# Two-layer conditioned transformer with window attention, latent attention and routed experts

A Trainium2 kernel in raw Bass, and a series of changes to it. Each change is traced through the code, then its result is given.

Each engine runs its own instruction stream inside one `nc.Block()`, and named semaphores are the only order between the streams. A conditioning stage first computes `mod_d` in 24 row chunks that pass through two `adaw` slots, two banks of `PS` and two `adar` slots. Each of the two layers then projects its tokens, attends in pairs of token tiles, merges the two attention outputs through a gate, normalises, routes, and runs 16 experts whose rows are gathered from `x1_d` and added into `z_d` by the gpsimd engine. Both layers use the same semaphores: `Sems` adds layer 0's totals to every count of layer 1. Loops are traced with `Fori`, where the index is a register, and some iterations are peeled with a Python integer index so that a first wait can be left out.

## The inputs

The reference program's inputs, by name, type and shape:

~~~text
x: float32 [1, 1024, 1024]
c: float32 [1, 1024]
ctx: float32 [1, 256, 1024]
c_ctx: float32 [1024]
w_ada: float32 [2, 1024, 6144]
b_ada: float32 [2, 6144]
w_in: float32 [2, 1024, 3488]
attn_sink: float32 [2, 8]
mla_q_norm: float32 [2, 384]
mla_kv_norm: float32 [2, 256]
w_uq: float32 [2, 384, 768]
w_ukv: float32 [2, 256, 1024]
w_oa: float32 [2, 512, 1024]
w_ob: float32 [2, 512, 1024]
w_out: float32 [2, 1024, 1024]
ln1_g: float32 [2, 1024]
ln1_b: float32 [2, 1024]
w_router: float32 [2, 1024, 16]
w_exp_gate: float32 [2, 16, 1024, 1024]
w_exp_up: float32 [2, 16, 1024, 1024]
w_exp_down: float32 [2, 16, 1024, 1024]
ln2_g: float32 [2, 1024]
ln2_b: float32 [2, 1024]
~~~

## The kernel

This version passes the check below. Parts that the changes do not touch are left out, as marked.

~~~python
from contextlib import ExitStack
import concourse.bass as bass
import numpy as np
from concourse import mybir
F32 = mybir.dt.float32
U32 = mybir.dt.uint32
ALU = mybir.AluOpType
ACT = mybir.ActivationFunctionType
AX = mybir.AxisListType
P = 128
D = 1024
KD = D // P
CTX, SEQ = 256, 1024
TOK = CTX + SEQ
TC, TT = CTX // P, TOK // P
DEPTH = 2
GRID_W = 64
WH, WKV, WD = 8, 2, 64
MH, NOPE, ROPE, MV = 8, 64, 32, 64
QR, KVR = 384, 256
MQ = NOPE + ROPE
E, FF = 16, 1024
CAP_L, CAP_C = 2 * SEQ // E, 2 * CTX // E
THETA = 10000.0
LN_EPS, RMS_EPS, NEG = 1e-5, 1e-6, -1e30
ALPHA = float((2 * DEPTH) ** 0.25)
WSCALE = float(WD ** -0.5)
MSCALE = float(MQ ** -0.5)
C_KA, C_CKV, C_KR, C_QA, C_CQ, C_G = 0, 256, 512, 544, 1056, 1440
NPJ = C_G
def ds(i, n):
    return slice(i, i + n) if isinstance(i, int) else bass.ds(i, n)
class Sems:
    def __init__(self, sems, before=None):
        self.sems, self.before = sems, before or {}
    def __getitem__(self, name):
        return self.sems[name]
    def __call__(self, name, n):
        return self.sems[name], n + self.before.get(name, 0)
# ... lines 40 to 60 left out
def build(nc, a, out):
    with ExitStack() as ctx:
        def dram(name, shape):
            return nc.dram_tensor(name, shape, F32, kind="Internal").ap()
# ... lines 65 to 71 left out
        WORDS = 53200
        arena = ctx.enter_context(nc.sbuf_tensor("arena", [P, WORDS], F32))
        PS = ctx.enter_context(nc.psum_tensor("PS", [P, 8, 512], F32))
# ... lines 75 to 90 left out
        R = 512
        RING, SLOT = 12, KD * 256
        O = R + RING * SLOT
# ... lines 94 to 116 left out
        V = at(O + 10240, TT, MH * MV)
# ... lines 118 to 122 left out
        PM = at(R + 10240, 1280)
        PW = at(R + 11520, 640)
        PTM = at(R + 12160, 10, P)
        PTW = at(R + 13440, 5, P)
# ... lines 127 to 163 left out
        Y = at(O + 16128, D)
# ... lines 165 to 171 left out
        TL = [list(range(TT)), list(range(TC, TT))]
        NT = [len(t) for t in TL]
        NPAIR = [n // 2 for n in NT]
        CH = [[(0, 256), (256, 512), (768, 512)], [(256, 512), (768, 512)]]
        NCH = [len(c) for c in CH]
        NN = [CAP_L + CAP_C, CAP_L]
        def sems(names):
            return {n: ctx.enter_context(nc.semaphore(n)) for n in names}
        G = Sems(sems("const_in cond_in cT silc ada_in0 ada_in1 ada rowc mod_st modr_in modT modT_cp mod1 bars".split()))
        counts = layer_counts(TT, NCH[0], 32 + 4 * 80, 1)
        own = sems(counts)
        L = [Sems(own), Sems(own, counts)]
        block = ctx.enter_context(nc.Block())
        def x_rows(l, t):
            if l:
                return xs_d[ds(t * P, P), :]
            if isinstance(t, int) and t < TC:
                return a["ctx"][0, t * P:(t + 1) * P, :]
            return a["x"][0, ds((t - TC) * P, P), :]
        def tiles(eng, body, first=0):
            for t in range(first, TC):
                body(t, t, False)
            with eng.Fori(TC, TT - 1) as t:
                body(t, t, False)
            body(TT - 1, TT - 1, True)
        def kind(t):
            return 1 if isinstance(t, int) and t < TC else 0
        def mod_bc(l, v, part):
            r = (v * 6 + part) * KD
            return mod_d[l, r:r + KD, :].rearrange("(o k) p -> o (k p)", o=1).to_broadcast([P, D])
        def pairs(eng, l, body):
            if l == 0:
                body(0, 0, None)
                with eng.Fori(0, 4) as i:
                    body(i + 1, TC + i * 2, i)
            else:
                with eng.Fori(0, 4) as i:
                    body(i, TC + i * 2, i)
        UN = [(n // 16, (n % 16) // 2, n % 2) for n in range(32)]
        def nchunks(k, full):
            return (3, 2)[k] if full else 1
        def chunk_count(n, full):
            return sum(nchunks(UN[m][2], full) for m in range(n))
        def chunks_before(l, p, lp):
            if lp is None:
                return 0
            return p * chunk_count(32, True) if l else (p - 1) * chunk_count(32, True) + chunk_count(32, False)
        def peeled(eng, n, body):
            body(0)
            with eng.Fori(1, n) as i:
                body(i)
        def with_first(eng, body):
            body(0, False)
            with eng.Fori(1, E - 1) as e:
                body(e, False)
            body(E - 1, True)
        @block.sync
        def _(sp):
            def ld(dst, src, sem):
                sp.dma_start(dst, src).then_inc(sem, 16)
            ld(ident, a["ident"], G["const_in"])
            ld(crow[0:8, :], a["c"].rearrange("b (k p) -> (b k) p", p=P), G["cond_in"])
            ld(crow[8:16, :], a["c_ctx"].rearrange("(k p) -> k p", p=P), G["cond_in"])
            for l in range(DEPTH):
                with nc.allow_non_contiguous_dma(reason="five short columns"):
                    ld(gcol[:, l, 0:2], a["mla_kv_norm"][l].rearrange("(k p) -> p k", p=P), G["const_in"])
                    ld(gcol[:, l, 2:5], a["mla_q_norm"][l].rearrange("(k p) -> p k", p=P), G["const_in"])
                ld(sinks[:, l, 0, :], a["attn_sink"][l:l + 1, :].to_broadcast([P, WH]), G["const_in"])
            for l in range(DEPTH):
                def chunk(i, l=l):
                    for u in range(2):
                        j = l * 12 + i * 2 + u
                        if not isinstance(j, int) or j >= 2:
                            sp.wait_ge(G["ada"], j - 1)
                        cols = ds((i * 2 + u) * 512, 512)
                        ld(adaw[:, u], a["w_ada"][l].rearrange("(k p) n -> p k n", p=P)[:, :, cols], G[f"ada_in{u}"])
                        ld(adab[0:1, u, :], a["b_ada"][l:l + 1, cols], G[f"ada_in{u}"])
                peeled(sp, 6, chunk)
            sp.wait_ge(G["mod_st"], 16 * 12 * DEPTH)
            for l in range(DEPTH):
                ld(mrow[0:96, l, :], mod_d[l], G["modr_in"])
            for l in range(DEPTH):
                s = L[l]
                if l:
                    sp.wait_ge(*L[l - 1]("yt", 8 * E))
                    sp.wait_ge(*L[l - 1]("g2", NT[l - 1]))
                w = a["w_in"][l].rearrange("(k p) n -> p k n", p=P)
# ... lines 259 to 280 left out
                    sp.wait_ge(*s("qW_cp", t + 1))
                    ld(qW_d[ds(t, 1)].rearrange("o p n -> (o p) n"), qWs.rearrange("p a b -> p (a b)"), s["qW_st"])
                    sp.wait_ge(*s("qM_cp", 2 * t + 2))
                    ld(qM_d[ds(t, 1)].rearrange("o p n -> (o p) n"), qMs[0:MQ].rearrange("p a b -> p (a b)"), s["qM_st"])
                tiles(sp, step)
                sp.wait_ge(*s("qM_st", 16 * TT))
                sp.wait_ge(*s("qW_st", 16 * TT))
                for u in range(2):
                    ld(mask[:, u, :], a["wmask"], s["m_in"])
                sp.wait_ge(*s("m_in", 32))
                def pair(p, t0, lp):
                    for u in range(2):
                        if not (isinstance(p, int) and p == 0):
                            sp.wait_ge(*s("sM", p * 16 - 8 + 8 * u))
                            sp.wait_ge(*s("sW", p * 16 - 8 + 8 * u))
                            sp.wait_ge(*s("mxW", p * 16 - 8 + 8 * u))
                        ld(qMt[0:MQ, u].rearrange("p a b -> p (a b)"), qM_d[ds(t0 + u, 1)].rearrange("o p n -> (o p) n"), s[f"q_in{u}"])
                        ld(qWt[:, u].rearrange("p a b -> p (a b)"), qW_d[ds(t0 + u, 1)].rearrange("o p n -> (o p) n"), s[f"q_in{u}"])
                        if lp is None:
                            ld(mask[:, u, 256:384], a["edge"][0, 0], s[f"q_in{u}"])
                        elif u == 0:
                            ld(mask[:, 0, 256:384], a["edge"][0, ds(lp, 1)].rearrange("o p n -> (o p) n"), s[f"q_in{u}"])
                        else:
                            ld(mask[:, 1, 512:640], a["edge"][1, ds(lp, 1)].rearrange("o p n -> (o p) n"), s[f"q_in{u}"])
                pairs(sp, l, pair)
                sp.wait_ge(*s("pv", 32 * NPAIR[l]))
                for ci, (c0, cn) in enumerate(CH[l]):
                    ld(hTr[:, :, c0:c0 + cn], hT_d[:, :, c0:c0 + cn], s[f"hT_in{ci}"])
                def weights(i):
                    for u in range(2):
                        f = i * 2 + u
                        if not isinstance(i, int):
                            sp.wait_ge(*s("g", (f - 1) * NCH[l]))
                        wg = w[:, :, C_G:C_G + 2 * D].rearrange("p k (g n) -> p k g n", g=2)
                        ld(mwt[:, u, 0:8, :], wg[:, :, 0, ds(f * P, P)], s[f"mw_in{u}"])
                        ld(mwt[:, u, 8:16, :], wg[:, :, 1, ds(f * P, P)], s[f"mw_in{u}"])
                        ld(mwt[:, u, 16:20, :], a["w_oa"][l].rearrange("(k p) n -> p k n", p=P)[:, :, ds(f * P, P)], s[f"mw_in{u}"])
                        ld(mwt[:, u, 20:24, :], a["w_ob"][l].rearrange("(k p) n -> p k n", p=P)[:, :, ds(f * P, P)], s[f"mw_in{u}"])
                peeled(sp, 4, weights)
                ld(w_o, a["w_out"][l].rearrange("(k p) n -> p k n", p=P), s["wo_in"])
                sp.wait_ge(*s("mrg", 8 * NCH[l]))
                ld(gb1[:, 0, :], a["ln1_g"][l:l + 1, :].to_broadcast([P, D]), s["lnc_in"])
                ld(gb1[:, 1, :], a["ln1_b"][l:l + 1, :].to_broadcast([P, D]), s["lnc_in"])
                for v in range(2):
                    ld(m2b[:, v, :], mod_bc(l, v, 2), s["lnc_in"])
                ld(wrt, a["w_router"][l].rearrange("(k p) e -> p k e", p=P), s["lnc_in"])
                for v in range(2):
                    ld(m5b[:, v, :], mod_bc(l, v, 5), s["m5_in"])
# ... lines 329 to 342 left out
                def experts(e):
                    first = isinstance(e, int)
                    for c in range(RING):
                        if first:
                            if c == 0:
                                sp.wait_ge(*s("mrg", 8 * NCH[l]))
                            if c == 7:
                                sp.wait_ge(*s("y", NT[l]))
# ... lines 351 to 367 left out
                for u in range(2):
                    ld(z2[:, u, :], z_d[(t0 + u) * P:(t0 + u + 1) * P, :], s[f"z_in{u}"])
                with sp.Fori(0, NPAIR[l] - 1) as i:
                    for u in range(2):
                        sp.wait_ge(*s("n2", i * 2 + u + 1))
                        ld(z2[:, u, :], z_d[ds((i * 2 + u + 2 + t0) * P, P), :], s[f"z_in{u}"])
        @block.tensor
        def _(pe):
            def mms(o, pairs_, start=True, stop=True):
                n = len(pairs_)
                for i, (lt, rh) in enumerate(pairs_):
                    m = pe.matmul(o, lt, rh, start=start and i == 0, stop=stop and i == n - 1)
                return m
            def tr(o, i):
                return pe.transpose(o, i, ident)
            pe.wait_ge(G["const_in"], 16 * 7)
            pe.wait_ge(G["cond_in"], 32)
            pe.matmul(PS[:, 7, 0:16], crow[0:16, :], ident[0:16, 0:16], start=True, stop=True).then_inc(G["cT"], 1)
            pe.wait_ge(G["silc"], 2)
            for l in range(DEPTH):
                def chunk(i, l=l):
                    for u in range(2):
                        j = l * 12 + i * 2 + u
                        pe.wait_ge(G[f"ada_in{u}"], (l * 6 + i + 1) * 32)
                        if not isinstance(j, int) or j >= 2:
                            pe.wait_ge(G["rowc"], j - 1)
                        mms(PS[0:2, u, :], [(silc[:, :, k], adaw[:, u, k, :]) for k in range(KD)], stop=False)
                        pe.matmul(PS[0:2, u, :], ones1[0:1, :], adab[0:1, u, :], start=False, stop=True).then_inc(G["ada"], 1)
                peeled(pe, 6, chunk)
            pe.wait_ge(G["modr_in"], 32)
            for l in range(DEPTH):
                m = pe.matmul(PS[:, 2, l * 96:(l + 1) * 96], mrow[0:96, l, :], ident[0:96, 0:96], start=True, stop=True)
            m.then_inc(G["modT"], 1)
            for l in range(DEPTH):
                s = L[l]
                def x_transposes(t):
                    pe.wait_ge(*s("x_in", (t + 1) * 16))
                    for c in range(2):
                        for k in range(4):
                            m = tr(PS[:, 4 + c, k * P:(k + 1) * P], xb[:, (c * 4 + k) * P:(c * 4 + k + 1) * P])
                        m.then_inc(s["xT"], 1)
# ... lines 409 to 491 left out
                            def bank0():
                                m = pe.matmul(PS[:, 3, 0:256], q, kz[:, 0:256], start=True, stop=True)
                                if full:
                                    m = pe.matmul(PS[:, 3, 256:512], q, kz[:, ds((lp * 2 + u + 1) * P, 256)], start=True, stop=True)
                                return m
# ... lines 497 to 501 left out
                            def g(i=i, f=f):
                                if i == 0:
                                    head()
                                m = f()
                                if i == len(parts) - 1:
                                    m.then_inc(s["sW" if k else "sM"], 1)
# ... lines 508 to 570 left out
                with pe.Fori(1, 4) as i:
                    for u in range(2):
                        merge_block(i, u)
                pe.wait_ge(*s("mrg", 8 * NCH[l]))
                pe.wait_ge(*s("wo_in", 16))
                pe.wait_ge(*s("lnc_in", 16 * 5))
# ... lines 577 to 621 left out
                N = NN[l]
                def xg_transposes(e):
# ... lines 624 to 628 left out
                    for c in range(2):
                        for k in range(4):
                            m = tr(PS[:, c, k * P:(k + 1) * P], xg[:, (c * 4 + k) * P:(c * 4 + k + 1) * P])
                        if l or c == 0:
                            m.then_inc(s["xgT"], 1)
                    if l == 0:
                        for k in range(KD):
                            m = pe.matmul(PS[:, 2, k * 32:(k + 1) * 32], xgc[0:CAP_C, k * P:(k + 1) * P], ident[0:CAP_C, 0:CAP_C], start=True, stop=True)
                        m.then_inc(s["xgT"], 1)
                def expert(e, last):
                    pe.wait_ge(*s("xa", e + 1))
                    pe.wait_ge(*s("xd", e + 1))
                    for f in range(KD):
                        if f % 2 == 0:
                            pe.wait_ge(*s(f"ring{f // 2}", (e + 1) * 32))
                        if not (isinstance(e, int) and e == 0 and f < 2):
                            pe.wait_ge(*s("act", e * 8 + f - 1))
                        for h in range(2):
                            m = mms(PS[:, 3 + f % 2, h * N:(h + 1) * N],
                                    [(ring[:, (f // 2) * 2 + h, k, (f % 2) * P:(f % 2 + 1) * P], xgT[:, k, 0:N]) for k in range(KD)])
                        m.then_inc(s["au"], 1)
                    for d in range(KD):
                        if d % 2 == 0:
                            pe.wait_ge(*s(f"ring{4 + d // 2}", (e + 1) * 16))
                        if d == 0:
                            pe.wait_ge(*s("act", (e + 1) * 8))
                        if not (isinstance(e, int) and e == 0 and d < 2):
                            pe.wait_ge(*s("yc_d" if d % 2 else "yc_a", e * 4 + d // 2))
                        mms(PS[:, 5 + d % 2, 0:N], [(ring[:, 8 + d // 2, k, (d % 2) * P:(d % 2 + 1) * P], actT[:, k, 0:N]) for k in range(KD)]).then_inc(s["yt"], 1)
                    pe.wait_ge(*s("yc_a", e * 4 + 4))
                    pe.wait_ge(*s("yc_d", e * 4 + 4))
                    if not (isinstance(e, int) and e == 0):
                        pe.wait_ge(*s("ylat", 2 * e))
                        if l == 0:
                            pe.wait_ge(*s("yctx", 2 * e))
                    for r in range(2):
                        for j in range(4):
                            m = tr(PS[:, (7, 0)[r], j * P:(j + 1) * P], yT[:, r * 4 + j, 0:P])
                        if l == 0:
                            for j in range(4):
                                m = pe.matmul(PS[0:CAP_C, 1 + r, j * P:(j + 1) * P], yT[:, r * 4 + j, P:P + CAP_C], ident, start=True, stop=True)
                        m.then_inc(s["bk"], 1)
                    if not last:
                        xg_transposes(e + 1)
# ... lines 673 to 676 left out
        def _(act):
            A = act.activation
            act.wait_ge(G["cT"], 1)
            A(silc.rearrange("p v k -> p (v k)"), PS[:, 7, 0:16], ACT.Silu).then_inc(G["silc"], 1)
            act.wait_ge(G["modT"], 1)
            A(arena[:, 128:320], PS[:, 2, 0:192], ACT.Copy).then_inc(G["modT_cp"], 1)
            for l in range(DEPTH):
# ... lines 684 to 733 left out
                def pair(p, t0, lp):
                    full = lp is not None
                    ch0 = chunks_before(l, p, lp)
                    def expo(n):
                        u, h, k = UN[n]
                        cnt = p * 16 + n // 2
                        act.wait_ge(*s("mxW" if k else "mxM", cnt + 1))
                        if k == 0:
                            nk = 1280 if full else 256
                            if n >= 2 or not (isinstance(p, int) and p == 0):
                                act.wait_ge(*s("tr", ch0 + chunk_count(n - 1, full) if n >= 2 else ch0))
                            src = PS[:, 0:3, :].rearrange("p b n -> p (b n)")[:, 0:nk]
                            A(PM[:, 0:nk], src, ACT.Exp, scale=MSCALE, bias=stat[:, 32 + u * 8 + h:33 + u * 8 + h],
                              accum_out=stat[:, 64 + u * 8 + h:65 + u * 8 + h]).then_inc(s["pM"], 1)
                        else:
                            nk = 640 if full else 256
                            A(PW[:, 0:nk], PW[:, 0:nk], ACT.Exp, bias=stat[:, 48 + u * 8 + h:49 + u * 8 + h],
                              accum_out=stat[:, 80 + u * 8 + h:81 + u * 8 + h]).then_inc(s["pW"], 1)
                    def copy_chunk(n, c):
                        u, h, k = UN[n]
                        nkt = ((10, 5)[k]) if full else 2
                        dst = (PTM, PTW)[k]
                        a0, a1 = c * 4, min(c * 4 + 4, nkt)
                        act.wait_ge(*s("tr", ch0 + chunk_count(n, full) + c + 1))
                        A(dst[:, a0:a1, :].rearrange("p a b -> p (a b)"), PS[:, 5, 0:(a1 - a0) * P], ACT.Copy).then_inc(s["pt"], 1)
                    expo(0)
                    for n in range(32):
                        u, h, k = UN[n]
                        copy_chunk(n, 0)
                        if n < 31:
                            expo(n + 1)
                        if full:
                            copy_chunk(n, 1 if k else 2)
                        if n == 16 or n == 31:
                            fu = 0 if n == 16 else 1
                            act.wait_ge(*s("es", p * 2 + fu + 1))
                            A(stat[:, 16:24], stat[:, 8:16], ACT.Exp).then_inc(s["tot"], 1)
                        if n == 18 or n == 31:
                            fu = 0 if n == 18 else 1
                            for kk in range(2):
                                act.wait_ge(*s("fT", (p * 2 + fu) * 2 + kk + 1))
                                dst = (obT, oaT)[kk]
                                A(dst[:, :, ds((t0 + fu) * P, P)], PS[:, 5, :].rearrange("p (a b) -> p a b", a=4), ACT.Copy).then_inc(s["fcp"], 1)
# ... lines 777 to 791 left out
                def ln_a(t):
                    n = t - TL[l][0]
                    act.wait_ge(*s("lnv", n + 1))
                    A(stat[:, 7:8], stat[:, 9:10], ACT.Sqrt, bias=epsc[:, 0:1]).then_inc(s["lnr"], 1)
                    act.wait_ge(*s("lnb", n + 1))
                    A(xn, zt, ACT.Identity, scale=stat[:, 10:11], bias=stat[:, 11:12]).then_inc(s["lnn"], 1)
# ... lines 798 to 810 left out
                if l == 0:
# ... lines 812 to 814 left out
                    ln_a(2)
                with act.Fori(TC + 1, TT) as t:
                    tr_a(t - 1)
                    ln_a(t)
# ... lines 819 to 823 left out
                N = NN[l]
                def rows_a(e):
                    act.wait_ge(*s("xgT", 2 * e + 1))
                    if not (isinstance(e, int) and e == 0):
                        act.wait_ge(*s("au", e * 8))
                    for k in range(4):
                        m = A(xgT[:, k, 0:P], PS[:, 0, k * P:(k + 1) * P], ACT.Identity,
                              scale=modT[:, l, 0, 4, k:k + 1], bias=modT[:, l, 0, 3, k:k + 1])
                    if l == 0:
                        act.wait_ge(*s("xgT", 2 * e + 2))
                        for k in range(KD):
                            m = A(xgT[:, k, P:N], PS[:, 2, k * 32:(k + 1) * 32], ACT.Identity,
                                  scale=modT[:, l, 1, 4, k:k + 1], bias=modT[:, l, 1, 3, k:k + 1])
                    m.then_inc(s["xa"], 1)
                def expert(e, last):
                    for f in range(KD):
                        act.wait_ge(*s("au", e * 8 + f + 1))
                        if not (isinstance(e, int) and e == 0 and f < 2):
                            act.wait_ge(*s("act", e * 8 + f - 1))
                        A(silb[:, f % 2, 0:N], PS[:, 3 + f % 2, 0:N], ACT.Silu).then_inc(s["sil"], 1)
                    for d in range(0, KD, 2):
                        act.wait_ge(*s("yt", e * 8 + d + 1))
                        if d == 0 and not (isinstance(e, int) and e == 0):
                            act.wait_ge(*s("bk", 2 * e))
                        A(yT[:, d, 0:N], PS[:, 5, 0:N], ACT.Copy).then_inc(s["yc_a"], 1)
                    if not last:
                        rows_a(e + 1)
                rows_a(0)
                with_first(act, expert)
                def norm_pair(i):
                    for u in range(2):
                        n = i * 2 + u
                        act.wait_ge(*s("st2", n + 1))
                        A(stat[:, 24 + u:25 + u], stat[:, 27 + 2 * u:28 + 2 * u], ACT.Sqrt, bias=epsc[:, 0:1]).then_inc(s["sq2"], 1)
                        act.wait_ge(*s("rs2", n + 1))
                        if u == 0 and not isinstance(i, int):
                            act.wait_ge(*s("out_st", i * 32))
                        A(o2[:, u, :], z2[:, u, :], ACT.Identity, scale=stat[:, 12 + 2 * u:13 + 2 * u], bias=stat[:, 13 + 2 * u:14 + 2 * u]).then_inc(s["n2"], 1)
                    for u in range(2):
                        n = i * 2 + u
                        act.wait_ge(*s("g2", n + 1))
                        dst = xs_d[ds(n * P, P), :] if l < DEPTH - 1 else out[0, ds(n * P, P), :]
                        act.dma_start(dst, o2[:, u, :]).then_inc(s["out_st"], 16)
                peeled(act, NPAIR[l], norm_pair)
            act.wait_ge(*L[DEPTH - 1]("out_st", 16 * NT[DEPTH - 1]))
        @block.vector
        def _(dve):
            def TTR(o, x, y, op):
                return dve.tensor_tensor(o, x, y, op)
            dve.memset(ones1, 1.0).then_inc(G["silc"], 1)
            dve.memset(epsc[:, 0:1], LN_EPS)
            dve.memset(epsc[:, 1:2], RMS_EPS).then_inc(G["bars"], 1)
            dve.wait_ge(G["const_in"], 16 * 7)
            for l in range(DEPTH):
                dve.tensor_scalar(sinks[:, l, 1, :], sinks[:, l, 0, :], -1.0, None, ALU.mult).then_inc(G["bars"], 1)
            def row(i):
                for u in range(2):
                    dve.wait_ge(G["ada"], i * 2 + u + 1)
                    if not isinstance(i, int):
                        dve.wait_ge(G["mod_st"], i * 32)
                    dve.tensor_copy(adar[0:2, u, :], PS[0:2, u, :]).then_inc(G["rowc"], 1)
            peeled(dve, 12, row)
            dve.wait_ge(G["modT_cp"], 1)
            for l in range(DEPTH):
                for v in range(2):
                    for part in (1, 4):
                        m = dve.tensor_scalar(modT[:, l, v, part, :], modT[:, l, v, part, :], 1.0, None, ALU.add)
            m.then_inc(G["mod1"], 1)
            def rope(dst, src, table, h, half, tmp):
                w = 4 * half
                C = table[:, 0:w]
                S = table[:, w:2 * w]
                x = src.rearrange("p h (a s n) -> p h a s n", a=2, s=2)
                t = tmp.rearrange("p h (a s n) -> p h a s n", a=2, s=2)
                Sv = S.rearrange("p (a s n) -> p a s n", a=2, s=2)
                TTR(dst, src, C.unsqueeze(1).to_broadcast([P, h, w]), ALU.mult)
                for i in range(2):
                    if h == 1:
                        TTR(t[:, 0, :, i, :], x[:, 0, :, 1 - i, :], Sv[:, :, i, :], ALU.mult)
                    else:
                        TTR(t[:, :, :, i, :], x[:, :, :, 1 - i, :], Sv[:, :, i, :].unsqueeze(1).to_broadcast([P, h, 2, half]), ALU.mult)
                dve.drain()
                return TTR(dst, dst, tmp, ALU.add)
            for l in range(DEPTH):
                s = L[l]
# ... lines 909 to 966 left out
                tiles(dve, step)
                dve.wait_ge(*s("m_in", 32))
                def pair(p, t0, lp):
                    full = lp is not None
                    ch0 = chunks_before(l, p, lp)
                    def stats(n):
                        u, h, k = UN[n]
                        cnt = p * 16 + n // 2
                        if k == 0:
                            nk = 1280 if full else 256
                            dve.wait_ge(*s("sM", cnt + 1))
                            src = PS[:, 0:3, :].rearrange("p b n -> p (b n)")[:, 0:nk]
                            dve.tensor_reduce(stat[:, 31:32], src, AX.X, ALU.max, negate=True)
                            dve.drain()
                            dve.tensor_scalar(stat[:, 32 + u * 8 + h:33 + u * 8 + h], stat[:, 31:32], MSCALE, None, ALU.mult).then_inc(s["mxM"], 1)
                        else:
                            nk = 640 if full else 256
                            dve.wait_ge(*s("sW", cnt + 1))
                            dve.wait_ge(*s(f"q_in{u}", p * 48 + 48))
                            if n >= 2 or not (isinstance(p, int) and p == 0):
                                dve.wait_ge(*s("tr", ch0 + chunk_count(n - 1, full) if n >= 2 else ch0))
                            src = PS[:, 3:5, :].rearrange("p b n -> p (b n)")[:, 0:nk]
                            dve.nop(nofuse=True)
                            dve.tensor_tensor_reduce(out=PW[:, 0:nk], in0=src, in1=mask[:, u, 0:nk], scale=WSCALE, scalar=-3.0e38,
                                                     op0=ALU.add, op1=ALU.max, accum_out=stat[:, 30:31])
                            dve.drain()
                            dve.tensor_scalar(stat[:, 48 + u * 8 + h:49 + u * 8 + h], stat[:, 30:31], -1.0, sinks[:, l, 1, h:h + 1], ALU.mult, ALU.min).then_inc(s["mxW"], 1)
                    def copy_chunk(n, c):
                        dve.wait_ge(*s("tr", ch0 + chunk_count(n, full) + c + 1))
                        dve.tensor_copy(PTM[:, 4:8, :].rearrange("p a b -> p (a b)"), PS[:, 5, :]).then_inc(s["pt"], 1)
                    def finish(u):
                        dve.wait_ge(*s("pW", p * 16 + 8 * u + 8))
                        TTR(stat[:, 8:16], stat[:, 48 + u * 8:56 + u * 8], sinks[:, l, 0, :], ALU.add).then_inc(s["es"], 1)
                        dve.wait_ge(*s("tot", p * 2 + u + 1))
                        TTR(stat[:, 80 + u * 8:88 + u * 8], stat[:, 80 + u * 8:88 + u * 8], stat[:, 16:24], ALU.add)
                        dve.drain()
                        dve.reciprocal(stat[:, 80 + u * 8:88 + u * 8], stat[:, 80 + u * 8:88 + u * 8])
                        dve.reciprocal(stat[:, 64 + u * 8:72 + u * 8], stat[:, 64 + u * 8:72 + u * 8])
                        dve.drain()
                        dve.wait_ge(*s("pv", p * 32 + 16 * u + 16))
                        if u or not (isinstance(p, int) and p == 0):
                            dve.wait_ge(*s("fT", (p * 2 + u) * 2))
                        for kk, c in ((0, 64), (1, 80)):
                            r = stat[:, c + u * 8:c + 8 + u * 8].unsqueeze(2).to_broadcast([P, 8, 64])
                            TTR(osb[:, kk, :].rearrange("p (h d) -> p h d", h=8), PS[:, 6 + kk, :].rearrange("p (h d) -> p h d", h=8), r, ALU.mult).then_inc(s["osb"], 1)
                    stats(0)
                    for n in range(32):
                        if n < 31:
                            stats(n + 1)
                        if full and UN[n][2] == 0:
                            copy_chunk(n, 1)
                        if n == 16:
                            finish(0)
                    finish(1)
                pairs(dve, l, pair)
                def merge_block(f, u):
                    for ci, (c0, cn) in enumerate(CH[l]):
# ... lines 1024 to 1028 left out
                        dve.drain()
                        TTR(mrgT[:, ds(f, 1), c0:c0 + cn].rearrange("p o n -> p (o n)"), sg[:, set_, 0, 0:cn], sg[:, set_, 1, 0:cn], ALU.add).then_inc(s["mrg"], 1)
                for u in range(2):
                    merge_block(u, u)
# ... lines 1033 to 1036 left out
                def ln_d(t):
                    n = t - TL[l][0]
                    v = kind(t)
                    dve.wait_ge(*s("y", n + 1))
                    TTR(zt, PS[:, 0:2, :].rearrange("p b n -> p (b n)"), m2b[:, v, :], ALU.mult).then_inc(s["y_used"], 1)
                    dve.drain()
                    dve.wait_ge(*s("xr_in", (n + 1) * 16))
                    dve.scalar_tensor_tensor(out=zt, in0=xr, scalar=ALPHA, in1=zt, op0=ALU.mult, op1=ALU.add).then_inc(s["zs"], 1)
                    dve.drain()
                    for h in range(2):
# ... lines 1047 to 1051 left out
                    dve.drain()
                    dve.tensor_scalar(stat[:, 11:12], stat[:, 8:9], stat[:, 10:11], -1.0, ALU.mult, ALU.mult).then_inc(s["lnb"], 1)
                    dve.wait_ge(*s("lnn", n + 1))
                    TTR(xn, xn, gb1[:, 0, :], ALU.mult)
                    dve.drain()
                    if not (isinstance(n, int) and n == 0):
                        dve.wait_ge(*s("x1T", 2 * n))
                        dve.wait_ge(*s("x1_st", 16 * n))
                        dve.wait_ge(*s("z_set", n))
                    TTR(x1t, xn, gb1[:, 1, :], ALU.add).then_inc(s["x1"], 1)
                def tr_d(t):
                    n = t - TL[l][0]
# ... lines 1064 to 1093 left out
                dve.drain()
                TTR(av, av, stat[:, 32:32 + nt].unsqueeze(2).to_broadcast([P, nt, E]), ALU.mult).then_inc(s["aff"], 1)
                dve.wait_ge(*s("affT", 1))
                dve.tensor_copy(affT[0:E, tl * P:TOK], PS[0:E, 5:8, :].rearrange("p b n -> p (b n)")[:, tl * P:TOK])
                dve.drain()
                for src0, vv, ii, ff, cap, base in (
# ... lines 1100 to 1113 left out
                    dve.drain()
                    dve.tensor_scalar(ff[0:E, :], ii[0:E, :], float(base), None, ALU.add)
                    dve.drain()
                dve.drain().then_inc(s["topk"], 1)
# ... lines 1118 to 1124 left out
                dve.wait_ge(*s("m5_in", 32))
                dve.drain()
                N = NN[l]
                def stage(e, j, sem):
                    m = dve.tensor_copy(icur[:, j:j + 1], idxT[:, 0, ds(e, 1)])
                    if l == 0:
                        m = dve.tensor_copy(icur[0:CAP_C, j + 1:j + 2], idxT[0:CAP_C, 1, ds(e, 1)])
                    m.then_inc(s[sem], 1)
                def rows_d(e):
                    dve.wait_ge(*s("xgT", 2 * e + 2))
                    if not (isinstance(e, int) and e == 0):
                        dve.wait_ge(*s("au", e * 8))
                    for k in range(4, 8):
                        m = dve.tensor_scalar(xgT[:, k, 0:P], PS[:, 1, (k - 4) * P:(k - 3) * P], modT[:, l, 0, 4, k:k + 1],
                                              modT[:, l, 0, 3, k:k + 1], ALU.mult, ALU.add)
                    m.then_inc(s["xd"], 1)
                def expert(e, last):
                    if not last:
                        dve.wait_ge(*s("gat", (e + 1) * 16 * (2 - l)))
                        stage(e + 1, 0, "stage_g")
                    for f in range(KD):
                        dve.wait_ge(*s("sil", e * 8 + f + 1))
                        TTR(actT[:, f, 0:N], silb[:, f % 2, 0:N], PS[:, 3 + f % 2, N:2 * N], ALU.mult).then_inc(s["act"], 1)
                    for d in range(1, KD, 2):
                        dve.wait_ge(*s("yt", e * 8 + d + 1))
                        if d == 1 and not (isinstance(e, int) and e == 0):
                            dve.wait_ge(*s("bk", 2 * e))
                        dve.tensor_copy(yT[:, d, 0:N], PS[:, 6, 0:N]).then_inc(s["yc_d"], 1)
                    if not (isinstance(e, int) and e == 0):
                        dve.wait_ge(*s("sc", e * 16 * (2 - l)))
                    stage(e, 2, "stage_s")
                    for r in range(2):
                        dve.wait_ge(*s("bk", 2 * e + r + 1))
                        dve.scalar_tensor_tensor(out=Y[:, r * 512:(r + 1) * 512], in0=PS[:, (7, 0)[r], :], scalar=affS[:, 0, ds(e, 1)],
                                                 in1=m5b[:, 0, r * 512:(r + 1) * 512], op0=ALU.mult, op1=ALU.mult).then_inc(s["ylat"], 1)
                        if l == 0:
                            dve.scalar_tensor_tensor(out=Yc[0:CAP_C, r * 512:(r + 1) * 512], in0=PS[0:CAP_C, 1 + r, :],
                                                     scalar=affS[0:CAP_C, 1, ds(e, 1)], in1=m5b[0:CAP_C, 1, r * 512:(r + 1) * 512],
                                                     op0=ALU.mult, op1=ALU.mult).then_inc(s["yctx"], 1)
                    if not last:
                        rows_d(e + 1)
# ... lines 1166 to 1169 left out
                with dve.Fori(0, NPAIR[l]) as i:
                    for u in range(2):
# ... lines 1172 to 1180 left out
                        dve.tensor_scalar(stat[:, 13 + 2 * u:14 + 2 * u], stat[:, 26 + 2 * u:27 + 2 * u], stat[:, 12 + 2 * u:13 + 2 * u], -1.0,
                                          ALU.mult, ALU.mult).then_inc(s["rs2"], 1)
                    for u in range(2):
                        n = i * 2 + u
                        dve.wait_ge(*s("n2", n + 1))
                        TTR(o2[:, u, :], o2[:, u, :], gb2[:, 0, :], ALU.mult)
                        dve.drain()
                        TTR(o2[:, u, :], o2[:, u, :], gb2[:, 1, :], ALU.add).then_inc(s["g2"], 1)
        @block.gpsimd
        def _(pool):
            for l in range(DEPTH):
                with pool.Fori(0, 6) as i:
                    for u in range(2):
                        j = l * 12 + i * 2 + u
                        pool.wait_ge(G["rowc"], j + 1)
                        dst = mod_d[l].rearrange("(v k) p -> v (k p)", v=2)[:, ds((i * 2 + u) * 512, 512)]
                        pool.dma_start(dst, adar[0:2, u, :]).then_inc(G["mod_st"], 16)
            for l in range(DEPTH):
                s = L[l]
                pool.wait_ge(*s("mrg", 8 * NCH[l]))
                tl = TL[l][0]
                def take(t):
                    n = t - tl
                    if not (isinstance(n, int) and n == 0):
                        pool.wait_ge(*s("y", n))
                    pool.tensor_copy(mst, mrgT[:, :, ds(t * P, P)]).then_inc(s["mst"], 1)
                def scale_x(t):
                    n = t - tl
                    pool.wait_ge(*s("x1", n + 1))
                    if not (isinstance(n, int) and n == 0):
                        pool.wait_ge(*s("z_st", 16 * n))
                    pool.nop(nofuse=True)
                    pool.tensor_scalar(zs, x1t, ALPHA, None, ALU.mult).then_inc(s["z_set"], 1)
                take(tl)
                if l == 0:
                    take(1)
                    scale_x(0)
                    take(2)
                    scale_x(1)
                with pool.Fori(TC + 1, TT) as t:
                    take(t)
                    scale_x(t - 1)
                scale_x(TT - 1)
                pool.wait_ge(*s("x1_st", 16 * NT[l]))
                pool.wait_ge(*s("z_st", 16 * NT[l]))
                pool.wait_ge(*s("y", NT[l]))
                def gather(e):
                    pool.wait_ge(*s("stage_g", e + 1))
                    if not (isinstance(e, int) and e == 0):
                        pool.wait_ge(*s("xgT", 2 * e))
                    pool.nop(nofuse=True)
                    pool.indirect_dma_start(out=xg, out_offset=None, in_=x1_d,
                                            in_offset=bass.IndirectOffsetOnAxis(ap=icur[:, 0:1], axis=0)).then_inc(s["gat"], 16)
                    if l == 0:
# ... lines 1235 to 1237 left out
                def expert(e, last):
                    if not last:
                        gather(e + 1)
                    pool.wait_ge(*s("stage_s", e + 1))
                    pool.wait_ge(*s("ylat", 2 * e + 2))
                    if not (isinstance(e, int) and e == 0):
                        pool.wait_ge(*s("sc", e * 16 * (2 - l)))
                    pool.nop(nofuse=True)
                    pool.indirect_dma_start(out=z_d, out_offset=bass.IndirectOffsetOnAxis(ap=icur[:, 2:3], axis=0), in_=Y,
                                            in_offset=None, compute_op=ALU.add).then_inc(s["sc"], 16)
                    if l == 0:
                        pool.wait_ge(*s("yctx", 2 * e + 2))
                        pool.nop(nofuse=True)
                        pool.indirect_dma_start(out=z_d, out_offset=bass.IndirectOffsetOnAxis(ap=icur[0:CAP_C, 3:4], axis=0),
                                                in_=Yc[0:CAP_C, :], in_offset=None, compute_op=ALU.add).then_inc(s["sc"], 16)
                gather(0)
                with_first(pool, expert)
_INS = ["x", "c", "ctx", "c_ctx", "w_ada", "b_ada", "w_in", "attn_sink", "mla_q_norm", "mla_kv_norm", "w_uq", "w_ukv",
# ... lines 1256 to 1279 left out
def kernel(**inputs):
# ... lines 1281 to 1288 left out
    for name, v in everything.items():
        arrays[f"in_{name}"] = v
        args[name] = nc.dram_tensor(f"in_{name}", v.shape, _mybir.dt.from_np(v.dtype), kind="ExternalInput").ap()
    out = nc.dram_tensor("out_0", (1, SEQ, D), F32, kind="ExternalOutput").ap()
# ... lines 1293 to 1296 left out
~~~

## The check

Each version is built for the chip and then run in the instruction-level simulator with its race detector on. The run must end, and the outputs must be finite and agree with the reference within bounds. A version can fail by a data race (a PSUM bank conflict among them), a semaphore race, a deadlock, NaN or inf, wrong values, a read of memory that it has not written, or a refusal by the build. The simulator fills memory that was never written with NaN and refuses most reads of bytes that still belong to an earlier tile.

## Change 1, to the kernel above

~~~diff
--- before.py
+++ after.py
@@ -216,10 +216,6 @@
             if lp is None:
                 return 0
             return p * chunk_count(32, True) if l else (p - 1) * chunk_count(32, True) + chunk_count(32, False)
-        def peeled(eng, n, body):
-            body(0)
-            with eng.Fori(1, n) as i:
-                body(i)
         def with_first(eng, body):
             body(0, False)
             with eng.Fori(1, E - 1) as e:
@@ -238,15 +234,16 @@
                     ld(gcol[:, l, 2:5], a["mla_q_norm"][l].rearrange("(k p) -> p k", p=P), G["const_in"])
                 ld(sinks[:, l, 0, :], a["attn_sink"][l:l + 1, :].to_broadcast([P, WH]), G["const_in"])
             for l in range(DEPTH):
-                def chunk(i, l=l):
+                with sp.Fori(0, 6) as i:
                     for u in range(2):
                         j = l * 12 + i * 2 + u
-                        if not isinstance(j, int) or j >= 2:
+                        if l == 0:
+                            sp.wait_ge(G["ada"], i * 2)
+                        else:
                             sp.wait_ge(G["ada"], j - 1)
                         cols = ds((i * 2 + u) * 512, 512)
                         ld(adaw[:, u], a["w_ada"][l].rearrange("(k p) n -> p k n", p=P)[:, :, cols], G[f"ada_in{u}"])
                         ld(adab[0:1, u, :], a["b_ada"][l:l + 1, cols], G[f"ada_in{u}"])
-                peeled(sp, 6, chunk)
             sp.wait_ge(G["mod_st"], 16 * 12 * DEPTH)
             for l in range(DEPTH):
                 ld(mrow[0:96, l, :], mod_d[l], G["modr_in"])
@@ -306,17 +303,15 @@
                 sp.wait_ge(*s("pv", 32 * NPAIR[l]))
                 for ci, (c0, cn) in enumerate(CH[l]):
                     ld(hTr[:, :, c0:c0 + cn], hT_d[:, :, c0:c0 + cn], s[f"hT_in{ci}"])
-                def weights(i):
+                with sp.Fori(0, 4) as i:
                     for u in range(2):
                         f = i * 2 + u
-                        if not isinstance(i, int):
-                            sp.wait_ge(*s("g", (f - 1) * NCH[l]))
+                        sp.wait_ge(*s("g", i * 2 * NCH[l]))
                         wg = w[:, :, C_G:C_G + 2 * D].rearrange("p k (g n) -> p k g n", g=2)
                         ld(mwt[:, u, 0:8, :], wg[:, :, 0, ds(f * P, P)], s[f"mw_in{u}"])
                         ld(mwt[:, u, 8:16, :], wg[:, :, 1, ds(f * P, P)], s[f"mw_in{u}"])
                         ld(mwt[:, u, 16:20, :], a["w_oa"][l].rearrange("(k p) n -> p k n", p=P)[:, :, ds(f * P, P)], s[f"mw_in{u}"])
                         ld(mwt[:, u, 20:24, :], a["w_ob"][l].rearrange("(k p) n -> p k n", p=P)[:, :, ds(f * P, P)], s[f"mw_in{u}"])
-                peeled(sp, 4, weights)
                 ld(w_o, a["w_out"][l].rearrange("(k p) n -> p k n", p=P), s["wo_in"])
                 sp.wait_ge(*s("mrg", 8 * NCH[l]))
                 ld(gb1[:, 0, :], a["ln1_g"][l:l + 1, :].to_broadcast([P, D]), s["lnc_in"])
@@ -385,15 +380,16 @@
             pe.matmul(PS[:, 7, 0:16], crow[0:16, :], ident[0:16, 0:16], start=True, stop=True).then_inc(G["cT"], 1)
             pe.wait_ge(G["silc"], 2)
             for l in range(DEPTH):
-                def chunk(i, l=l):
+                with pe.Fori(0, 6) as i:
                     for u in range(2):
                         j = l * 12 + i * 2 + u
                         pe.wait_ge(G[f"ada_in{u}"], (l * 6 + i + 1) * 32)
-                        if not isinstance(j, int) or j >= 2:
+                        if l == 0:
+                            pe.wait_ge(G["rowc"], i * 2)
+                        else:
                             pe.wait_ge(G["rowc"], j - 1)
                         mms(PS[0:2, u, :], [(silc[:, :, k], adaw[:, u, k, :]) for k in range(KD)], stop=False)
                         pe.matmul(PS[0:2, u, :], ones1[0:1, :], adab[0:1, u, :], start=False, stop=True).then_inc(G["ada"], 1)
-                peeled(pe, 6, chunk)
             pe.wait_ge(G["modr_in"], 32)
             for l in range(DEPTH):
                 m = pe.matmul(PS[:, 2, l * 96:(l + 1) * 96], mrow[0:96, l, :], ident[0:96, 0:96], start=True, stop=True)
@@ -850,13 +846,13 @@
                         rows_a(e + 1)
                 rows_a(0)
                 with_first(act, expert)
-                def norm_pair(i):
+                with act.Fori(0, NPAIR[l]) as i:
                     for u in range(2):
                         n = i * 2 + u
                         act.wait_ge(*s("st2", n + 1))
                         A(stat[:, 24 + u:25 + u], stat[:, 27 + 2 * u:28 + 2 * u], ACT.Sqrt, bias=epsc[:, 0:1]).then_inc(s["sq2"], 1)
                         act.wait_ge(*s("rs2", n + 1))
-                        if u == 0 and not isinstance(i, int):
+                        if u == 0:
                             act.wait_ge(*s("out_st", i * 32))
                         A(o2[:, u, :], z2[:, u, :], ACT.Identity, scale=stat[:, 12 + 2 * u:13 + 2 * u], bias=stat[:, 13 + 2 * u:14 + 2 * u]).then_inc(s["n2"], 1)
                     for u in range(2):
@@ -864,7 +860,6 @@
                         act.wait_ge(*s("g2", n + 1))
                         dst = xs_d[ds(n * P, P), :] if l < DEPTH - 1 else out[0, ds(n * P, P), :]
                         act.dma_start(dst, o2[:, u, :]).then_inc(s["out_st"], 16)
-                peeled(act, NPAIR[l], norm_pair)
             act.wait_ge(*L[DEPTH - 1]("out_st", 16 * NT[DEPTH - 1]))
         @block.vector
         def _(dve):
@@ -876,13 +871,12 @@
             dve.wait_ge(G["const_in"], 16 * 7)
             for l in range(DEPTH):
                 dve.tensor_scalar(sinks[:, l, 1, :], sinks[:, l, 0, :], -1.0, None, ALU.mult).then_inc(G["bars"], 1)
-            def row(i):
+            with dve.Fori(0, 12) as i:
                 for u in range(2):
-                    dve.wait_ge(G["ada"], i * 2 + u + 1)
-                    if not isinstance(i, int):
-                        dve.wait_ge(G["mod_st"], i * 32)
+                    j = i * 2 + u
+                    dve.wait_ge(G["ada"], j + 1)
+                    dve.wait_ge(G["mod_st"], i * 32)
                     dve.tensor_copy(adar[0:2, u, :], PS[0:2, u, :]).then_inc(G["rowc"], 1)
-            peeled(dve, 12, row)
             dve.wait_ge(G["modT_cp"], 1)
             for l in range(DEPTH):
                 for v in range(2):
@@ -1131,7 +1125,10 @@
                         m = dve.tensor_copy(icur[0:CAP_C, j + 1:j + 2], idxT[0:CAP_C, 1, ds(e, 1)])
                     m.then_inc(s[sem], 1)
                 def rows_d(e):
-                    dve.wait_ge(*s("xgT", 2 * e + 2))
+                    if l == 0:
+                        dve.wait_ge(*s("xgT", 2 * e + 2))
+                    else:
+                        dve.wait_ge(*s("xgT", 2 * e + 2))
                     if not (isinstance(e, int) and e == 0):
                         dve.wait_ge(*s("au", e * 8))
                     for k in range(4, 8):
~~~

The change replaces the `peeled` helper with plain `Fori` loops from zero on the sync, tensor, scalar and vector engines, adjusting the waits inside, and splits the `xgT` wait in `rows_d` into two identical branches. Two things are to be checked: whether the layer-0 `ada` and `rowc` waits at `i * 2` protect both slots without a circular wait, and whether the first-iteration `g`, `mod_st` and `out_st` waits can be met.

In layer 0, iteration `i` loads rows 2i and 2i + 1. Slot 0 of `adaw` and `adab` was last read for row 2i − 2, which raises `ada` to 2i − 1; slot 1 for row 2i − 1, which raises it to 2i. So `sp.wait_ge(G["ada"], i * 2)` frees both slots, and `rowc` at `i * 2` frees both banks. Rows up to 2i − 1 were loaded in earlier iterations and need nothing from iteration `i`, so no circle forms. Layer 1 keeps `j - 1`.

`mod_st` at `i * 32` is 0 first, then counts 2i stores whose `rowc` increments are already made. `g` at `i * 2 * NCH[l]` adds 0 first, then asks for blocks 0 to 2i − 1, all loaded before. `out_st` at `i * 32` counts 2i stores issued earlier on the scalar queue. In layer 1 the carried totals belong to layer 0's merge, which precedes the `yt` count that sync awaits, and to its ten stores, already issued on the scalar queue. Both `xgT` branches ask for `2 * e + 2`, so that wait is unaltered.

Verdict: it passes the check.

Result: the version passed the check.

## Change 2, on top of change 1

This one passes the check and is taken as given; a later change starts from it.

~~~diff
--- before.py
+++ after.py
@@ -1125,10 +1125,7 @@
                         m = dve.tensor_copy(icur[0:CAP_C, j + 1:j + 2], idxT[0:CAP_C, 1, ds(e, 1)])
                     m.then_inc(s[sem], 1)
                 def rows_d(e):
-                    if l == 0:
-                        dve.wait_ge(*s("xgT", 2 * e + 2))
-                    else:
-                        dve.wait_ge(*s("xgT", 2 * e + 2))
+                    dve.wait_ge(*s("xgT", 2 * e + 2))
                     if not (isinstance(e, int) and e == 0):
                         dve.wait_ge(*s("au", e * 8))
                     for k in range(4, 8):
@@ -1206,7 +1203,6 @@
                     pool.wait_ge(*s("x1", n + 1))
                     if not (isinstance(n, int) and n == 0):
                         pool.wait_ge(*s("z_st", 16 * n))
-                    pool.nop(nofuse=True)
                     pool.tensor_scalar(zs, x1t, ALPHA, None, ALU.mult).then_inc(s["z_set"], 1)
                 take(tl)
                 if l == 0:
~~~

## Change 3, on top of change 1

~~~diff
--- before.py
+++ after.py
@@ -284,13 +284,14 @@
                 sp.wait_ge(*s("qW_st", 16 * TT))
                 for u in range(2):
                     ld(mask[:, u, :], a["wmask"], s["m_in"])
-                sp.wait_ge(*s("m_in", 32))
                 def pair(p, t0, lp):
                     for u in range(2):
                         if not (isinstance(p, int) and p == 0):
                             sp.wait_ge(*s("sM", p * 16 - 8 + 8 * u))
                             sp.wait_ge(*s("sW", p * 16 - 8 + 8 * u))
                             sp.wait_ge(*s("mxW", p * 16 - 8 + 8 * u))
+                        elif u == 0:
+                            sp.wait_ge(*s("m_in", 32))
                         ld(qMt[0:MQ, u].rearrange("p a b -> p (a b)"), qM_d[ds(t0 + u, 1)].rearrange("o p n -> (o p) n"), s[f"q_in{u}"])
                         ld(qWt[:, u].rearrange("p a b -> p (a b)"), qW_d[ds(t0 + u, 1)].rearrange("o p n -> (o p) n"), s[f"q_in{u}"])
                         if lp is None:
@@ -827,7 +828,7 @@
                               scale=modT[:, l, 0, 4, k:k + 1], bias=modT[:, l, 0, 3, k:k + 1])
                     if l == 0:
                         act.wait_ge(*s("xgT", 2 * e + 2))
-                        for k in range(KD):
+                        for k in range(4):
                             m = A(xgT[:, k, P:N], PS[:, 2, k * 32:(k + 1) * 32], ACT.Identity,
                                   scale=modT[:, l, 1, 4, k:k + 1], bias=modT[:, l, 1, 3, k:k + 1])
                     m.then_inc(s["xa"], 1)
@@ -1134,6 +1135,10 @@
                     for k in range(4, 8):
                         m = dve.tensor_scalar(xgT[:, k, 0:P], PS[:, 1, (k - 4) * P:(k - 3) * P], modT[:, l, 0, 4, k:k + 1],
                                               modT[:, l, 0, 3, k:k + 1], ALU.mult, ALU.add)
+                    if l == 0:
+                        for k in range(4, 8):
+                            m = dve.tensor_scalar(xgT[:, k, P:N], PS[:, 2, k * 32:(k + 1) * 32], modT[:, l, 1, 4, k:k + 1],
+                                                  modT[:, l, 1, 3, k:k + 1], ALU.mult, ALU.add)
                     m.then_inc(s["xd"], 1)
                 def expert(e, last):
                     if not last:
@@ -1206,7 +1211,6 @@
                     pool.wait_ge(*s("x1", n + 1))
                     if not (isinstance(n, int) and n == 0):
                         pool.wait_ge(*s("z_st", 16 * n))
-                    pool.nop(nofuse=True)
                     pool.tensor_scalar(zs, x1t, ALPHA, None, ALU.mult).then_inc(s["z_set"], 1)
                 take(tl)
                 if l == 0:
~~~

The change moves the sync engine's `m_in` wait into `pair`, hands the context columns of `xgT` for `k` 4 to 7 from the scalar to the vector engine, and drops the `pool.nop` in `scale_x`. Two things are to be checked: whether both engines' reads of bank 2 of `PS` are ordered as required, and whether in each layer the `wmask` loads finish before edge loads overwrite parts of `mask`.

In layer 0 the tensor engine writes the context columns of an expert to `PS[:, 2, k * 32:(k + 1) * 32]` and raises `xgT` to `2 * e + 2`. The scalar engine waits for that count and reads bank 2 for `k` 0 to 3. The vector engine waits for the same count and, after its four bank-1 operations, reads bank 2 for `k` 4 to 7. Both read all 128 partitions. For experts after the first, their `au` wait comes from the tensor engine too; in the printed lines `xa` and `xd` are awaited by the tensor engine alone. Nothing puts either reader first. The Trainium skill's PSUM page counts two reads of one bank and quadrant as a collision even at disjoint columns, so expert 0 already breaks.

The `mask` place holds a second fault: in layer 1 `p` is a register, the `elif` is never traced, and edge loads follow `wmask` unwaited. It is met later, because sync enters layer 1 only after layer 0's `yt` reaches `8 * E`, and `yt` needs `xa` and `xd` of expert 0. The reads of bank 2 race first.

Verdict: it fails with a data race.

Result: the version failed with a data race.

~~~text
PsumBankConflict: PSUM bank conflict (core 0): Activation READ(PS) and the earlier DVE READ(PS) both use PSUM bank 2, partitions 0-31, and nothing orders them: the earlier instruction is DVE instruction #1165 and engine Activation is only synchronized with DVE instructions through #1157. Two engines may not access one 2048-byte PSUM bank within the same 32-partition quadrant at the same time, reads included and whether or not their bytes overlap (here partitions 0-127 on DVE and 0-127 on Activation): the bank is one single-ported RAM per partition and the hardware does not arbitrate. On trn2 the NEFF runs to completion and NRT reports TRAINIUM_NC_ERROR_TYPE_PSUM_COLLISION (NRT_EXEC_COMPLETED_WITH_ERR, code 1004), a colliding read can return corrupted data and a colliding Activation or DVE write is mostly dropped; measured for every pairing of a PE write, an Activation read or write and a DVE read or write in one block, clean across quadrants and across banks. Order the two with a semaphore wait, or put them on different banks. (neuron-cc's scheduler fences such pairs, in a pass concourse does not run; Tile serializes the accesses to each PSUM bank.)
[cut]
~~~

## Change 4, to the kernel above

~~~diff
--- before.py
+++ after.py
@@ -876,13 +876,12 @@
             dve.wait_ge(G["const_in"], 16 * 7)
             for l in range(DEPTH):
                 dve.tensor_scalar(sinks[:, l, 1, :], sinks[:, l, 0, :], -1.0, None, ALU.mult).then_inc(G["bars"], 1)
-            def row(i):
+            with dve.Fori(0, 12) as i:
                 for u in range(2):
-                    dve.wait_ge(G["ada"], i * 2 + u + 1)
-                    if not isinstance(i, int):
-                        dve.wait_ge(G["mod_st"], i * 32)
+                    j = i * 2 + u
+                    dve.wait_ge(G["ada"], j + 1)
+                    dve.wait_ge(G["mod_st"], i * 32)
                     dve.tensor_copy(adar[0:2, u, :], PS[0:2, u, :]).then_inc(G["rowc"], 1)
-            peeled(dve, 12, row)
             dve.wait_ge(G["modT_cp"], 1)
             for l in range(DEPTH):
                 for v in range(2):
@@ -1131,7 +1130,10 @@
                         m = dve.tensor_copy(icur[0:CAP_C, j + 1:j + 2], idxT[0:CAP_C, 1, ds(e, 1)])
                     m.then_inc(s[sem], 1)
                 def rows_d(e):
-                    dve.wait_ge(*s("xgT", 2 * e + 2))
+                    if l == 0:
+                        dve.wait_ge(*s("xgT", 2 * e + 2))
+                    else:
+                        dve.wait_ge(*s("xgT", 2 * e + 2))
                     if not (isinstance(e, int) and e == 0):
                         dve.wait_ge(*s("au", e * 8))
                     for k in range(4, 8):
~~~

The change turns the vector engine's peeled `row` loop into one `Fori(0, 12)` that always waits on `mod_st`, and writes the `xgT` wait in `rows_d` as two identical branches. Two things are to be checked: whether the `mod_st` wait at `i * 32` can be met in every iteration and protects `adar`, and whether the `xgT` count `2 * e + 2` is right in both layers.

Iteration `i` of the new loop copies rows 2i and 2i + 1 into `adar` slots 0 and 1. The gpsimd engine stores each row after `rowc` reaches `j + 1` and adds 16 to `mod_st`. At i = 0 the wait asks for 0. Later `i * 32` asks for the 2i stores of rows 0 to 2i − 1, whose `rowc` increments the vector engine made in earlier iterations, so no store needs the copy that is waiting for it. Once the count is met, the last stores from both slots have landed and the slots may be rewritten. `ada` at `j + 1` equals the old `i * 2 + u + 1`, and 12 iterations of two rows still raise `rowc` to 24.

In layer 0 `xgT` rises after the bank-0 transposes and after the bank-2 matmuls; in layer 1 after bank 0 and after bank 1. That is two per expert in both. The bank-1 transposes come before the second increment, and matmuls complete in order. Both branches trace the same wait, `2 * e + 2`, and it is right for each layer.

Verdict: it passes the check.

Result: the version passed the check.

## Change 5, on top of change 2

~~~diff
--- before.py
+++ after.py
@@ -284,13 +284,14 @@
                 sp.wait_ge(*s("qW_st", 16 * TT))
                 for u in range(2):
                     ld(mask[:, u, :], a["wmask"], s["m_in"])
-                sp.wait_ge(*s("m_in", 32))
                 def pair(p, t0, lp):
                     for u in range(2):
                         if not (isinstance(p, int) and p == 0):
                             sp.wait_ge(*s("sM", p * 16 - 8 + 8 * u))
                             sp.wait_ge(*s("sW", p * 16 - 8 + 8 * u))
                             sp.wait_ge(*s("mxW", p * 16 - 8 + 8 * u))
+                        elif u == 0:
+                            sp.wait_ge(*s("m_in", 32))
                         ld(qMt[0:MQ, u].rearrange("p a b -> p (a b)"), qM_d[ds(t0 + u, 1)].rearrange("o p n -> (o p) n"), s[f"q_in{u}"])
                         ld(qWt[:, u].rearrange("p a b -> p (a b)"), qW_d[ds(t0 + u, 1)].rearrange("o p n -> (o p) n"), s[f"q_in{u}"])
                         if lp is None:
@@ -1203,6 +1204,7 @@
                     pool.wait_ge(*s("x1", n + 1))
                     if not (isinstance(n, int) and n == 0):
                         pool.wait_ge(*s("z_st", 16 * n))
+                    pool.nop(nofuse=True)
                     pool.tensor_scalar(zs, x1t, ALPHA, None, ALU.mult).then_inc(s["z_set"], 1)
                 take(tl)
                 if l == 0:
~~~

The change moves the sync engine's `m_in` wait from before the pair loop into `pair`, under the branch for a Python-integer pair 0, and puts the `pool.nop` back into `scale_x`. Two things are to be checked: whether in each layer the `wmask` loads finish before edge loads write the same columns of `mask`, and whether the `x1` and `z_st` waits still precede the write of `zs`.

In layer 0 `pairs` calls `body(0, 0, None)`, so `p` is the integer 0, the `elif u == 0` branch is traced, and sync waits for `m_in` at 32 before any edge load. In layer 1 `pairs` runs `body(i, TC + i * 2, i)` inside `Fori(0, 4)`. There `p` is a register, the first branch is taken for both units, and no `m_in` wait is traced. At i = 0 its `sM`, `sW` and `mxW` waits ask for layer 0's totals less 8, then for the totals, all met before sync enters layer 1.

So layer 1 issues two full-width `wmask` loads, taking `m_in` from 32 to 48 and 64, and then the edge load into `mask[:, 0, 256:384]` with only layer 0's 32 awaited. The Trainium skill's DMA page states that two DMAs on one queue are not ordered in their writes. The `wmask` data can land over the edge columns.

In `scale_x` the `x1` and `z_st` waits still precede the `nop` and the write of `zs`, so that place holds. The two writes of `mask` race.

Verdict: it fails with a data race.

Result: the version failed with a data race.

~~~text
RaceCondition: Single-core race (core 0)
WRITE(arena) without proper synchronization with prior op WRITE(arena) that updates m_in to 48, but this WRITE only waited on m_in >= 32. Both are SDMA packets (numbered per (queue, engine) ring, over the whole run, in the order their producers registered them): prior is packets on HWDGE queue of SP (qSPDynamicHW) engines 0,1,2,3,4,5,6,7,8,9,10,11,12,13,14,15 (#476 on engine 0); current is packets on HWDGE queue of SP (qSPDynamicHW) engines 0,1,2,3,4,5,6,7,8,9,10,11,12,13,14,15 (#480 on engine 0): same ring (engine 0), but no packet from #476 up to (not including) #480 carries DMB or WB, and a [cut]
[cut]
~~~

## Change 6, to the kernel above

~~~diff
--- before.py
+++ after.py
@@ -238,15 +238,16 @@
                     ld(gcol[:, l, 2:5], a["mla_q_norm"][l].rearrange("(k p) -> p k", p=P), G["const_in"])
                 ld(sinks[:, l, 0, :], a["attn_sink"][l:l + 1, :].to_broadcast([P, WH]), G["const_in"])
             for l in range(DEPTH):
-                def chunk(i, l=l):
+                with sp.Fori(0, 6) as i:
                     for u in range(2):
                         j = l * 12 + i * 2 + u
-                        if not isinstance(j, int) or j >= 2:
+                        if l == 0:
+                            sp.wait_ge(G["ada"], i * 2)
+                        else:
                             sp.wait_ge(G["ada"], j - 1)
                         cols = ds((i * 2 + u) * 512, 512)
                         ld(adaw[:, u], a["w_ada"][l].rearrange("(k p) n -> p k n", p=P)[:, :, cols], G[f"ada_in{u}"])
                         ld(adab[0:1, u, :], a["b_ada"][l:l + 1, cols], G[f"ada_in{u}"])
-                peeled(sp, 6, chunk)
             sp.wait_ge(G["mod_st"], 16 * 12 * DEPTH)
             for l in range(DEPTH):
                 ld(mrow[0:96, l, :], mod_d[l], G["modr_in"])
~~~

The change replaces the sync engine's peeled `chunk` loop with a `Fori(0, 6)` whose `ada` wait is `i * 2` in layer 0 and `j - 1` in layer 1, leaving the other engines' loops peeled. Two things are to be checked: whether each `ada` wait keeps `adaw` and `adab` slots unchanged until they are consumed, and whether those waits can always be met given the tensor engine's `ada_in0`, `ada_in1` and `rowc` waits.

In layer 0, iteration `i` of the sync loop fills slot 0 for row 2i and slot 1 for row 2i + 1. Slot 0 was last read for row 2i − 2, after which `ada` is 2i − 1, and slot 1 for row 2i − 1, after which it is 2i. The increment sits on the `adab` matmul, last of its row, and matmuls complete in order, so `ada` at `i * 2` frees `adaw` and `adab` in both slots. In layer 1 row `j` waits for `j - 1`, the count after row j − 2 in the same slot.

For `ada` to reach 2i the tensor engine needs `ada_in0` and `ada_in1` at 32 * i. Each iteration adds two loads of 16 to each, so the i earlier iterations supply exactly that. For row 2i − 1 it also needs `rowc` at 2i − 2, which the vector engine raises after rows up to 2i − 3, again loaded earlier. Nothing in iteration `i` is needed for its own wait, and iteration 0 waits for 0. Layer 1's waits are those of the old loop, so every wait is met.

Verdict: it passes the check.

Result: the version passed the check.
